# A change to a kernel

A Trainium2 kernel in raw Bass. Each change is traced through the code before it is run; then its result is given, and at the end why.

## The inputs

From the reference program:

~~~python
D_MODEL = 1024
BATCH = 1
SEQ = 256
DEPTH = 1
DEC_BATCH = 1
DEC_SEQ = 256
PAST_LEN = 128
N_MOD = 6
D_SGU = D_MODEL
CHUNK = 128
SGU_HEADS = D_SGU // 128
SGU_HEAD_DIM = D_SGU // SGU_HEADS
D_POOL = D_MODEL
POOL_WINDOWS = (2, 4, 8, 16)
POOL_GROUPS = len(POOL_WINDOWS)
POOL_GROUP_DIM = D_POOL // POOL_GROUPS
N_BRANCH = 2
D_IN = 2 * D_SGU + D_POOL + N_BRANCH * D_MODEL
N_GROUPS = 4
EXPERTS_PER_GROUP = 8
N_EXPERTS = N_GROUPS * EXPERTS_PER_GROUP
TOP_K = 2
D_EXPERT = D_MODEL // 2
EXPERT_BLOCK = 128
ALPHA = (2.0 * DEPTH) ** 0.25
BETA = (8.0 * DEPTH) ** -0.25
LN_EPS = 1e-5
kernel_name = "hybrid_sgu_pool_hmoe_encoder"
_drawn_inputs = setup_inputs
def setup_inputs(seed: int = 0) -> dict:
    key = jax.random.key(seed)
    ks = jax.random.split(key, 32)
    def nrm(k, shape, scale):
        return jax.random.normal(k, shape, jnp.float32) * scale
    L, D = DEPTH, D_MODEL
    return {
        "x_prompt": nrm(ks[0], (BATCH, SEQ, D), 1.0),
        "x_sample": nrm(ks[1], (DEC_BATCH, DEC_SEQ, D), 1.0),
        "c_prompt": nrm(ks[2], (BATCH, D), 1.0),
        "c_sample": nrm(ks[3], (DEC_BATCH, D), 1.0),
        "w_mod": nrm(ks[4], (L, D, N_MOD * D), 0.5 * D ** -0.5),
        "b_mod": nrm(ks[5], (L, N_MOD * D), 0.01),
        "w_in": nrm(ks[6], (L, D, D_IN), D ** -0.5),
        "b_in": nrm(ks[7], (L, D_IN), 0.01),
        "w_spatial": nrm(ks[8], (L, SGU_HEADS, CHUNK, CHUNK), CHUNK ** -0.5),
        "b_spatial": 1.0 + nrm(ks[9], (L, SGU_HEADS, CHUNK), 0.1),
        "sgu_g": 1.0 + nrm(ks[10], (L, D_SGU), 0.05),
        "sgu_b": nrm(ks[11], (L, D_SGU), 0.01),
        "w_pool": nrm(ks[12], (L, POOL_GROUPS, POOL_GROUP_DIM, POOL_GROUP_DIM), POOL_GROUP_DIM ** -0.5),
        "pool_scale": 1.0 + nrm(ks[13], (L, D_POOL), 0.05),
        "w_branch_a": nrm(ks[14], (L, D_SGU, D), D_SGU ** -0.5),
        "w_branch_b": nrm(ks[15], (L, D_POOL, D), D_POOL ** -0.5),
        "w_out": nrm(ks[16], (L, D, D), BETA * D ** -0.5),
        "ln1_g": 1.0 + nrm(ks[17], (L, D), 0.05),
        "ln1_b": nrm(ks[18], (L, D), 0.01),
        "w_router_group": nrm(ks[19], (L, D, N_GROUPS), D ** -0.5),
        "b_router_group": nrm(ks[20], (L, N_GROUPS), 0.01),
        "w_router_expert": nrm(ks[21], (L, D, N_EXPERTS), D ** -0.5),
        "b_router_expert": nrm(ks[22], (L, N_EXPERTS), 0.01),
        "w_exp_gate": nrm(ks[23], (L, N_EXPERTS, D, D_EXPERT), D ** -0.5),
        "w_exp_up": nrm(ks[24], (L, N_EXPERTS, D, D_EXPERT), D ** -0.5),
        "w_exp_down": nrm(ks[25], (L, N_EXPERTS, D_EXPERT, D), BETA * D_EXPERT ** -0.5),
        "ln2_g": 1.0 + nrm(ks[26], (L, D), 0.05),
        "ln2_b": nrm(ks[27], (L, D), 0.01),
    }
def setup_inputs(seed=0):
    import zlib
    import numpy as np
    out = dict(_drawn_inputs(seed))
    spreads = {}
    factors = {'b_mod': 8.0,
     'b_in': 8.0,
     'b_spatial': 8.0,
     'sgu_g': 22.994,
     'sgu_b': 64.0,
     'pool_scale': 8.0,
     'ln1_b': 5.219,
     'b_router_group': 57.491,
     'b_router_expert': 51.264,
     'ln2_b': 6.241}
    for name, (base, spread) in spreads.items():
        noise = np.random.default_rng([zlib.crc32(name.encode()), seed]).standard_normal(out[name].shape)
        drawn = base * np.exp(spread * noise) if base else spread * noise
        out[name] = __import__('jax').numpy.asarray(drawn.astype(out[name].dtype))
    for name, factor in factors.items():
        out[name] = (out[name] * factor).astype(out[name].dtype)
    return out
~~~

## The kernel

This version passes the check below. Parts that the changes do not touch are left out, as marked.

~~~python
import concourse.bass as bass
from concourse import mybir
from contextlib import ExitStack
from functools import partial
D = 1024
REQ = 2
SEQ = 256
TOK = REQ * SEQ
KC = D // 128
TILES = TOK // 128
HALF = 64
D_IN = 5 * D
NEXP = 32
NGRP = 4
EPG = NEXP // NGRP
DE = D // 2
FC = DE // 128
CAP = 64
# ... lines 19 to 23 left out
ALPHA = 2.0 ** 0.25
# ... lines 25 to 32 left out
def hybrid_encoder(nc, x_prompt, x_sample, c_prompt, c_sample, w_mod, b_mod, w_in, b_in, w_spatial,
# ... lines 34 to 42 left out
    with ctx:
        base = (nc.sbuf_base + 63) // 64 * 64
        def at(name, shape, dt, off):
            return nc.alloc_sbuf_tensor_at(name, shape, dt, offset=base + off)
        def sem(name):
            return ctx.enter_context(nc.semaphore(name))
        K = 1024
        SLOT = 48 * K
        R0 = 3 * SLOT
        S0 = R0 + 16 * K
        gate_w = [at(f"gate_w{s}", [128, KC, DE], f32, s * SLOT) for s in range(3)]
        up_w = [at(f"up_w{s}", [128, KC, DE], f32, s * SLOT + 16 * K) for s in range(3)]
        down_w = [at(f"down_w{d}", [128, FC, D], f32, d * SLOT + 32 * K) for d in range(2)]
        h2_hi = [at(f"h2_hi{i}", [128, KC, 128], f32r, 2 * SLOT + (32 + 4 * i) * K) for i in range(TILES)]
# ... lines 57 to 93 left out
        res = at("res", [128, TILES, D], f32, R0)
# ... lines 95 to 107 left out
        tab = at("tab", [1, 2, NEXP + 1], i32, S0 + 2528)
        slots = at("slots", [128, CAP], f32, S0 + 2816)
        next_slots = at("next_slots", [128, CAP], f32, S0 + 2048)
        T0 = S0 + 9728
# ... lines 112 to 131 left out
        h2 = [at(f"h2_{i}", [128, KC, 128], f32, T0 + o) for i, o in enumerate((12288, 16384, 20480, 8192))]
        h2_lo = [at(f"h2_lo{i}", [128, KC, 128], f32r, T0 + o) for i, o in enumerate((12288, 16384, 20480, 8192))]
# ... lines 134 to 145 left out
        prod = at("prod", [128, 2, TILES, NEXP], f32, T0 + 4480)
        rounds = at("rounds", [128, 5, NEXP], f32, T0 + 1536)
        before_m = at("before_m", [128, 4, 128], bf16, T0 + 512)
        request_m = at("request_m", [128, 2, 128], bf16, T0 + 5504)
        slot_tmp = at("slot_tmp", [128, 2, CAP], f32, T0 + 3456)
        assert Q0 + 3936 + base <= nc.sbuf_usable_end
# ... lines 152 to 163 stand in the diff
        x_t_x = at("x_t_x", [128, 2, 4, CAP], f32, T0)
        yout_x = at("yout_x", [128, 512], f32, T0 + 4096)
        B = [ctx.enter_context(nc.psum_tensor(f"bank{i}", [128, 512], f32)) for i in range(8)]
# ... lines 167 to 202 left out
        pe_rt = sem("pe_rt")
# ... lines 204 to 220 left out
        pe_out = sem("pe_out")
        dve_mean = sem("dve_mean")
        dve_h2t = sem("dve_h2t")
        act_rt = sem("act_rt")
        act_res = sem("act_res")
# ... lines 226 to 246 left out
        dve_m = sem("dve_m")
        dve_mlo = sem("dve_mlo")
# ... lines 249 to 255 stand in the diff
        act_sel = sem("act_sel")
        pool_pad = sem("pool_pad")
        pool_c = sem("pool_c")
        pool_win = sem("pool_win")
        e_gu = [sem(f"e_gu{s}") for s in range(3)]
        e_half = sem("e_half")
# ... lines 262 to 264 left out
        m_sem = {n: sem("e_" + n) for n in ("sl", "xs", "xr", "xtr", "xt", "gum", "silu", "hid", "htr", "ht", "ym", "yo")}
        x_sem = {n: sem("x_" + n) for n in ("sl", "xs", "xr", "xtr", "xt", "gum", "silu", "hid", "htr", "ht", "ym", "yo")}
        dve_selx = sem("dve_selx")
        f_g = [sem(f"f_g{i}") for i in range(TILES)]
        gum_half = sem("gum_half")
        sp_go = sem("sp_go")
# ... lines 271 to 299 left out
            def sync(self):
                self.e.wait_ge(self.s, self.n)
# ... lines 302 to 304 left out
        def unit_source(u):
            seg, half = u // 2, u % 2
# ... lines 307 to 309 left out
            else:
                src = win_cols(seg, half)
# ... lines 312 to 315 left out
        def gate_src(w, e):
            return w[0, bass.ds(e, 1), :, :].rearrange("a (p k) n -> p (a k) n", p=128)
        def columns_of(e, kc):
# ... lines 319 to 324 stand in the diff
        def _(sp):
            def load_unit(u):
                if u >= 2:
                    sp.wait_ge(dve_wlo, 4 * (u - 1))
                sp.dma_start(raw[:, u % 2, :, :], unit_source(u)).then_inc(s_w[u % 2], 16)
            def load_mod(m):
                sp.wait_ge(pe_mod, m - 1)
                sp.dma_start(modraw[:, m % 2, :, :], mod_source(m)).then_inc(s_m[m % 2], 16)
            for r, x in enumerate((x_prompt, x_sample)):
                sp.dma_start(xin[:, 2 * r:2 * r + 2, :], x[0, :, :].rearrange("(i p) d -> p i d", p=128)).then_inc(s_x[r], 16)
            for m in range(KC):
                if m == 6:
                    sp.dma_start(raw[:, 0, :, 0:256], unit_source(0)[:, :, 0:256]).then_inc(s_wfirst, 16)
                sp.dma_start(modraw0[m][:, :, :], mod_source(m)).then_inc(s_m0[m], 16)
            sp.dma_start(raw[:, 0, :, 256:512], unit_source(0)[:, :, 256:512]).then_inc(s_w[0], 16)
# ... lines 340 to 363 left out
            sp.wait_ge(pe_rt, 2 * TILES)
            load_down(1, 1)
            def next_gate_up(e, s):
                done = sp.value_load(tab[0:1, 1, bass.ds(e - 2, 1)], min_val=0, max_val=16)
                sp.wait_ge(m_sem["gum"], e - 2)
                sp.sem_inc(sp_go, 1)
                sp.wait_ge(x_sem["gum"], done + 1)
                sp.sem_inc(sp_go, 1)
                load_gate_up(e, s)
            def next_down(e, d):
                done = sp.value_load(tab[0:1, 1, bass.ds(e - 1, 1)], min_val=0, max_val=16)
                sp.wait_ge(m_sem["ym"], e - 1)
                sp.sem_inc(sp_go, 1)
                sp.wait_ge(x_sem["ym"], done + 1)
# ... lines 378 to 396 stand in the diff
                next_gate_up(e, e % 3)
                next_down(e, e % 2)
            for i, written, count in ((0, pool_f, 1), (2, f_o, 2), (1, pool_f, 2)):
                sp.wait_ge(written, count)
                for r, y in enumerate((y_prompt, y_sample)):
                    sp.dma_start(y[0, HALF * i:HALF * i + HALF, :], y_second[i][HALF * r:HALF * r + HALF, :]).then_inc(s_out, 16)
            sp.wait_ge(f_o, 4)
            last = TILES - 1
            sp.dma_start(y_prompt[0, HALF * last:HALF * last + HALF, :], y_second[last][0:HALF, :]).then_inc(s_out, 16)
            sp.wait_ge(s_out, 32 * TILES)
        @block.gpsimd
        def _(pool):
# ... lines 409 to 417 left out
            for kc in H_POOL:
                for r in range(REQ):
                    half = slice(SEQ * r, SEQ * r + SEQ)
# ... lines 421 to 487 left out
            for r in range(REQ):
                pool.dma_start(scale2_bc[HALF * r:HALF * r + HALF, :],
# ... lines 490 to 495 stand in the diff
                pool.dma_start(round_y[bass.ds(row, rows), 0:512], y[0:rows, :]).then_inc(done, 16)
                pool.dma_start(round_y[bass.ds(row, rows), 512:1024], y[64:64 + rows, :]).then_inc(done, 16)
            def turns_of(e):
                more = pool.value_load(tab[0:1, 0, bass.ds(e, 1)], min_val=0, max_val=7)
                first = pool.value_load(tab[0:1, 1, bass.ds(e, 1)], min_val=0, max_val=FURTHER)
                return more, first
            def further_rounds(e, more, first):
                def store_further(r):
                    turn = pool.snap(e + 1 + first + r)
                    pool.wait_ge(x_sem["yo"], first + r + 2)
                    pool.sem_inc(pool_go, 1)
# ... lines 507 to 515 left out
                pool.wait_ge(m_sem["yo"], e + 1)
# ... lines 517 to 540 left out
        def _(pe):
            def mm(out, lhsT, rhs, start=True, stop=True):
                return pe.matmul(out, lhsT, rhs, start=start, stop=stop, skip_group_check=True)
# ... lines 544 to 559 left out
            for i in range(TILES):
# ... lines 561 to 563 left out
                for kc in range(KC):
                    bank = B[2 * (i % 2) + kc // 4]
# ... lines 566 to 625 left out
            def pooled(g):
# ... lines 627 to 634 left out
                for o in range(2):
                    cols = slice(128 * o, 128 * o + 128)
# ... lines 637 to 687 left out
            def out_half(i, c):
                bank = B[2 * (i % 2) + c]
# ... lines 690 to 759 left out
            def count(first, last, lhsT, src, start=False, stop=False):
# ... lines 761 to 763 left out
            count(0, 4, nothing, 0, start=True)
            count(0, 3, before, 1)
            for back in range(1, TILES):
                count(back, 3, behind, 1)
                count(0, 3 - back, ahead, 1 + back)
            for i in range(TILES):
                x = count(4, 4, every, 1 + i, stop=(i == TILES - 1))
            x.then_inc(pe_lg, 1)
# ... lines 772 to 786 stand in the diff
                return x
            def x_transposes(rows, bank, chunks=range(4)):
# ... lines 789 to 801 stand in the diff
                pe.sem_inc(pe_go, 1)
                view = hd[CAP:128, :].rearrange("c (p f) -> c f p", f=FC)
                for fc in range(FC):
                    x = pe.transpose(bank[:, CAP * fc:CAP * fc + CAP], view[:, fc, :], ident[CAP:128, CAP:128])
                x.then_inc(sm["htr"], 1)
            def down(ht, d, bank, chunks):
                for fc in chunks:
# ... lines 809 to 826 stand in the diff
                        x = mm(B[2][:, 256 * (kc % 2):256 * (kc % 2) + 256], piece[i][:, kc, :], sel_group[:, i, :, :].rearrange("p a s -> p (a s)"),
# ... lines 828 to 842 stand in the diff
                pe.wait_ge(e_dn[d], 16 * (e // 2 + 1))
                if e == 0:
                    pe.wait_ge(act_rt, 2 * TILES + 1)
                else:
# ... lines 847 to 890 stand in the diff
                    pair_begun(n)
                if e == NEXP - 2:
                    pe.wait_ge(act_res, 1)
# ... lines 894 to 896 left out
                main_transposes(e)
# ... lines 898 to 903 left out
            def other_turns_ended(e):
                ahead = pe.value_load(tab[0:1, 1, e:e + 1], min_val=0, max_val=FURTHER)
                pe.wait_ge(x_sem["yo"], ahead + 1)
                pe.sem_inc(pe_go, 1)
            def expert(e):
# ... lines 909 to 912 left out
                main_gate_up(e)
                joined_again(pe, f"pe_{e}")
            def turns_of(e):
                more = pe.value_load(tab[0:1, 0, bass.ds(e, 1)], min_val=0, max_val=7)
# ... lines 917 to 923 stand in the diff
                selected(sel_x, B[7], 1).then_inc(x_sem["xs"], 1)
            def further_columns(turns):
                pe.wait_ge(x_sem["xr"], turns + 1)
                x_transposes(x_rows_x, B[6]).then_inc(x_sem["xtr"], 1)
            def further_column(kc):
                return x_t_x[:, kc // 4, kc % 4, :]
            def further_gate_up(e, turns):
                pe.wait_ge(x_sem["xt"], turns + 1)
                gate_up(further_column, e % 3, B[4], x_sem)
            def further_transposes(turns):
                pe.wait_ge(x_sem["hid"], turns + 1)
                h_transposes(sg_hid, B[7], x_sem)
            def further_down(e, turns):
                pe.wait_ge(x_sem["ht"], turns + 1)
                down(hid_t_x, e % 2, B[5], range(FC)).then_inc(x_sem["ym"], 1)
            def further_round(e, turns):
                further_selected(turns, x_sem["sl"], turns + 1)
# ... lines 941 to 944 left out
            def with_further(e):
# ... lines 946 to 955 left out
                if e > 2:
                    main_down(e - 1)
                for n in pairs[1:]:
                    pair_begun(n)
# ... lines 960 to 966 stand in the diff
                pe.wait_ge(e_dn[e % 2], 16 * (e // 2 + 1))
                further_down(e, first)
# ... lines 969 to 971 left out
                if e == NEXP - 1:
                    pe.wait_ge(act_res, 1)
# ... lines 974 to 977 left out
            def residual(i, c):
                mm(sums[i][c][:, :], ident, res[:, i, 512 * c:512 * c + 512], start=True, stop=False)
            def last_rows(i):
                for c in range(2):
                    rows = slice(CAP * c, CAP * c + CAP)
                    x = mm(sums[i][c][:, :], last_t[rows, i, :], yout[1][rows, :], start=False, stop=True)
# ... lines 984 to 999 stand in the diff
            residual(0, 0)
            residual(0, 1)
            main_transposes(NEXP - 1)
            main_down(NEXP - 1)
            pe.wait_ge(act_sel, 1)
            pe.wait_ge(m_sem["yo"], NEXP)
# ... lines 1006 to 1024 left out
        def _(act):
            def copy(out, in_, scale=1.0):
                return act.activation(out, in_, ACT.Copy, scale=scale)
# ... lines 1028 to 1052 left out
            for kc in H_ORDER:
                if kc == H_ORDER[0]:
                    act.wait_ge(dve_aff, 1)
                    for r in range(REQ):
                        x = act.activation(h_hi[:, kc, SEQ * r:SEQ * r + SEQ], n_t[:, kc, SEQ * r:SEQ * r + SEQ], ACT.Identity,
                                           scale=scale1p[:, kc, r:r + 1], bias=mod_t[:, 0, kc, r:r + 1])
# ... lines 1059 to 1088 left out
            def pool_evac(g):
                for o in range(2):
# ... lines 1091 to 1093 left out
                    act.activation(g32[o][:, :], MX[o][:, :], ACT.Copy,
                                   scale=pcol[:, 40 + 2 * g + o:41 + 2 * g + o]).then_inc(act_pt, 1)
# ... lines 1096 to 1186 left out
            def chunk_order(i):
                act.wait_ge(dve_h2, i + 1)
                copy(h2[i][:, :, :], z_row[i % 2][:, :].rearrange("t (p k) -> t k p", k=KC)).then_inc(act_h2, 1)
# ... lines 1190 to 1200 left out
                h2_columns(2, hb, (B[2], B[3]))
            deviation2(3)
# ... lines 1203 to 1208 stand in the diff
            act.wait_ge(dve_st, 3)
# ... lines 1210 to 1227 stand in the diff
            def hid_columns(sm, bank, ht, n):
# ... lines 1229 to 1235 stand in the diff
            act.sem_inc(x_sem["yo"], 1)
            def turns_of(e):
                more = act.value_load(tab[0:1, 0, bass.ds(e, 1)], min_val=0, max_val=7)
                first = act.value_load(tab[0:1, 1, bass.ds(e, 1)], min_val=0, max_val=FURTHER)
                return more, first
            def further_rows(turns):
                act.wait_ge(x_sem["xs"], turns + 1)
                copy(x_rows_x[0:CAP, :], B[6][0:CAP, :])
                copy(x_rows_x[CAP:128, :], B[7][CAP:128, :]).then_inc(x_sem["xr"], 1)
            def further_round(turns):
                further_rows(turns)
# ... lines 1247 to 1253 stand in the diff
                    act.wait_ge(pe_sel, 1)
                    copy(last_t[:, :, :].rearrange("p i n -> p (i n)"), B[2][:, :]).then_inc(act_sel, 1)
            def columns_ended(e):
                hid_columns(m_sem, B[3], hid_t, e)
                for n in pairs_selected(e):
                    pair_columns(n)
            def with_further(e):
# ... lines 1261 to 1264 left out
                gate_silu(x_sem, B[4], sg_hid, first, 1)
                hid_columns(x_sem, B[7], hid_t_x, first)
                with act.If(more > 1):
# ... lines 1268 to 1289 stand in the diff
                if e > 2:
# ... lines 1291 to 1298 stand in the diff
            act.activation(fin[:, 4, 0:1], eps_col[:, :], ACT.Sqrt).then_inc(act_sq, 1)
            def second_scaled(i):
                act.wait_ge(f_g[i], 32)
                copy(y_second[i][:, :], y_second[i][:, :], scale=route_w[:, 1, i:i + 1]).then_inc(f_s, 1)
# ... lines 1303 to 1307 left out
            def deviation(i):
# ... lines 1309 to 1311 left out
                act.activation(fin[:, 4, i:i + 1], fin[:, 3, i:i + 1], ACT.Sqrt, bias=eps_col[:, :], scale=1.0 / D).then_inc(act_sq, 1)
            sums = ((B[6], B[7]), (B[2], B[4]), (B[0], B[3]), (B[1], B[5]))
            def normed(i):
                act.wait_ge(f_nb, 1)
                for c in range(2):
                    act.activation(sums[i][c][:, :], y_first[i][:, 512 * c:512 * c + 512], ACT.Identity,
                                   scale=fin[:, 6, i:i + 1], bias=fin[:, 8, i:i + 1]).then_inc(f_u, 1)
# ... lines 1319 to 1329 left out
            last = TILES - 1
# ... lines 1331 to 1338 left out
        def _(dve):
# ... lines 1340 to 1390 left out
            def modulated(kc):
                for r in range(REQ):
                    half = slice(SEQ * r, SEQ * r + SEQ)
# ... lines 1394 to 1464 left out
            for n in range(8):
# ... lines 1466 to 1475 left out
                if n == 3:
                    dve.wait_ge(dve_row, 2)
                    for j in range(2):
                        rows = modrow[32 * j:32 * j + 2, 2, :]
# ... lines 1480 to 1645 left out
            dve.tensor_tensor(q1[:, 11, :], q1[:, 13, :], q1[:, 10, :], ALU.subtract).then_inc(dve_st, 1)
# ... lines 1647 to 1651 left out
            def slots_by_tile(w):
                return slots[:, :].rearrange("p (a n) -> p a n", a=1).broadcast_to([128, w, CAP])
            def chosen_pair(out, columns):
                return dve.tensor_tensor(out[:, :, :, :],
                                         slots[:, :].rearrange("p (i a s) -> p i a s", i=1, a=1).broadcast_to([128, TILES, 2, CAP]),
                                         columns.rearrange("p a (i s) -> p i a s", s=1).broadcast_to([128, TILES, 2, CAP]), ALU.is_equal)
            def chosen_rows(out, column):
                return dve.tensor_tensor(out, slots_by_tile(TILES),
# ... lines 1660 to 1667 stand in the diff
                link(dve.tensor_tensor(prod[:, :, :, :], onehot[:, :, :, :],
                                       place[:, :, :].rearrange("p (a i) n -> p a i n", a=1).broadcast_to([128, 2, TILES, NEXP]), ALU.mult))
# ... lines 1670 to 1672 left out
            dve.wait_ge(act_rt, 2 * TILES + 1)
            link(dve.tensor_reduce(q1[:, 14, :], q1[:, 2:6, :].rearrange("p g i -> p i g"), AX.X, ALU.add))
            dve.wait_ge(act_rt, 2 * TILES + 2)
# ... lines 1676 to 1701 left out
            def columns_in(xt, bank):
                return dve.tensor_copy(xt, bank[:, :].rearrange("p (k c s) -> p c k s", k=4, c=2))
# ... lines 1704 to 1727 left out
                dve.wait_ge(x_sem["yo"], turns + 1)
                dve.wait_ge(dve_gx, 6 * turns + 2)
                chosen_pair(sel_x, column.rearrange("p (a i) -> p a i", a=1).broadcast_to([128, 2, TILES])).then_inc(x_sem["sl"], 1)
            def further_columns(turns):
                dve.wait_ge(x_sem["xtr"], turns + 1)
                columns_in(x_t_x[:, :, :, :], B[6]).then_inc(x_sem["xt"], 1)
            def further_gate(e, turns):
                dve.tensor_scalar(side[:, 0, 3:4], n0[:, e:e + 1], -0.5, None, ALU.is_gt).then_inc(dve_gx, 1)
                dve.tensor_scalar(side[:, 1, 3:4], n0[:, e:e + 1], -0.5, None, ALU.is_le).then_inc(dve_gx, 1)
                dve.wait_ge(x_sem["yo"], turns + 1)
                dve.wait_ge(x_st, 32 * turns + 16)
                gate_of_slots(yout_x, dve_gx, 6 * turns + 4, side[:, 0, 3:4], side[:, 1, 3:4])
            def further_hidden(turns):
                dve.wait_ge(x_sem["silu"], turns + 1)
                dve.tensor_tensor(sg_hid[CAP:128, :], B[4][CAP:128, :], sg_hid[0:CAP, :], ALU.mult).then_inc(x_sem["hid"], 1)
            def further_out(turns):
                dve.wait_ge(x_sem["ym"], turns + 2)
                dve.tensor_tensor(yout_x[:, :], B[5][:, :], yout_x[:, :], ALU.mult).then_inc(x_sem["yo"], 1)
            def further_round(e, turns):
                further_chosen(e, turns)
                further_columns(turns)
                further_gate(e, turns)
# ... lines 1750 to 1756 stand in the diff
                                  ALU.is_equal).then_inc(m_sem["sl"], 1)
            def sides(e):
                w = min(3, NEXP - e)
                dve.tensor_scalar(side[:, 0, 0:w], n0[:, e:e + w], -0.5, None, ALU.is_gt).then_inc(dve_g, 1)
# ... lines 1761 to 1767 stand in the diff
                    dve.wait_ge(y_st[s], 16 * (e // 3))
                gate_of_slots(yout[s], dve_g, 2 * (e // 3 + 1) + 2 * e, side[:, 0, s:s + 1], side[:, 1, s:s + 1])
            def next_group(e):
                if e % 4 == 3 and e + 5 < NEXP:
                    chosen_group(e + 5)
            def out_rows(e):
                s = e % 3
                dve.wait_ge(m_sem["ym"], e + 1)
                dve.tensor_tensor(yout[s][:, :], B[1][:, :], yout[s][:, :], ALU.mult).then_inc(m_sem["yo"], 1)
# ... lines 1777 to 1782 left out
                dve.wait_ge(m_sem["yo"], e + 1)
# ... lines 1784 to 1793 left out
            def with_further(e):
# ... lines 1795 to 1799 left out
                dve.wait_ge(dve_selx, e)
                further_counted(e)
                dve.wait_ge(dve_gx, 6 * first + 2)
                dve.sem_inc(x_sem["sl"], 1)
                further_gate(e, first)
                further_hidden(first)
                further_out(first)
                with dve.If(more > 1):
# ... lines 1808 to 1842 stand in the diff
                parted(dve, f"dve_{e}", more)
                if e > 2:
# ... lines 1845 to 1852 stand in the diff
            sums = ((B[6], B[7]), (B[2], B[4]), (B[0], B[3]), (B[1], B[5]))
            def joined(i):
# ... lines 1855 to 1963 left out
~~~

## The check

Each version is built for the chip and then run in the instruction-level simulator with its race detector on. The run must end, and the outputs must be finite and agree with the reference within bounds. A version can fail by a data race, a semaphore race, a deadlock, NaN or inf, wrong values, a read of memory that it has not written, or a refusal by the build. The simulator fills memory that was never written with NaN and refuses most reads of bytes that still belong to an earlier tile.

## Change 1, to the kernel above

~~~diff
--- before.py
+++ after.py
@@ -152,12 +152,14 @@
         x_by_expert = at("x_by_expert", [128, 4, KC, CAP], f32, T0 + 24576)
         x_by_pair = at("x_by_pair", [128, 4, 4, 2, CAP], f32, T0 + 24576)
         x_rows = at("x_rows", [128, 512], f32, S0 + 5632)
+        x_rows_b = at("x_rows_b", [128, 512], f32, S0 + 3584)
         hid_t = at("hid_t", [128, FC, CAP], f32, S0 + 512)
         sel = at("sel", [128, TILES, 2, CAP], f32r, T0 + 32768)
         sel_group = at("sel_group", [128, TILES, 4, CAP], f32r, T0 + 32768)
         slot_of = at("slot_of", [128, NEXP, TILES], f32, S0 + 1536)
         hid_t_x = at("hid_t_x", [128, FC, CAP], f32, T0)
         sg_hid = at("sg_hid", [128, DE], f32, T0 + 36864)
+        sg_second = at("sg_second", [128, DE], f32, T0 + 34816)
         sel_x = at("sel_x", [128, TILES, 2, CAP], f32r, T0)
         yout = [at(f"yout{i}", [128, 512], f32, o) for i, o in enumerate((T0 + 2048, S0 + 3584, S0 + 5632))]
         x_rows_x = at("x_rows_x", [128, 512], f32, T0)
@@ -249,7 +251,8 @@
         dve_h2 = sem("dve_h2")
         act_h2 = sem("act_h2")
         act_h2hi = sem("act_h2hi")
-        dve_h2lo = sem("dve_h2lo")
+        pool_h2hi = sem("pool_h2hi")
+        pool_h2lo = sem("pool_h2lo")
         dve_rt = sem("dve_rt")
         dve_sel = sem("dve_sel")
         pe_sel = sem("pe_sel")
@@ -319,6 +322,10 @@
             if e // 4 % 2 == 0:
                 return x_by_expert[:, e % 4, kc, :]
             return x_by_pair[:, kc // 2, e % 4, kc % 2, :]
+        def gate_bank(e):
+            return B[2] if e == 1 else B[0]
+        def hid_of(e):
+            return sg_second if e == 1 else sg_hid
         def pairs_selected(e):
             return {2: (0, 1), 3: (2, 3)}.get(e, (e,) if 4 <= e < NEXP - 4 else ())
         @block.sync
@@ -378,19 +385,19 @@
                 sp.sem_inc(sp_go, 1)
                 load_down(e, d)
             sp.wait_ge(dve_rt, 2)
-            for e in range(3, NEXP - 2):
-                if e == 3:
-                    done = sp.value_load(tab[0:1, 1, 1:2], min_val=0, max_val=16)
-                    for first, freed, loaded in ((0, gum_half, e_half), (2, m_sem["gum"], e_gu[0])):
-                        sp.wait_ge(freed, 1)
-                        sp.sem_inc(sp_go, 1)
-                        sp.wait_ge(x_sem["gum"], done + 1)
-                        sp.sem_inc(sp_go, 1)
-                        for tile, w in ((gate_w[0], w_exp_gate), (up_w[0], w_exp_up)):
-                            for k in (first, first + 4):
-                                sp.dma_start(tile[:, k:k + 2, :], gate_src(w, 3)[:, k:k + 2, :]).then_inc(loaded, 16)
-                else:
-                    next_gate_up(e, e % 3)
+            done = sp.value_load(tab[0:1, 1, 1:2], min_val=0, max_val=16)
+            for half, freed, loaded in ((slice(0, KC // 2), gum_half, e_half), (slice(KC // 2, KC), m_sem["gum"], e_gu[0])):
+                sp.wait_ge(freed, 1)
+                sp.sem_inc(sp_go, 1)
+                sp.wait_ge(x_sem["gum"], done + 1)
+                sp.sem_inc(sp_go, 1)
+                for tile, w in ((gate_w[0], w_exp_gate), (up_w[0], w_exp_up)):
+                    sp.dma_start(tile[:, half, :], gate_src(w, 3)[:, half, :]).then_inc(loaded, 16)
+            next_gate_up(4, 1)
+            next_down(2, 0)
+            next_down(3, 1)
+            for e in range(5, NEXP - 2):
+                next_gate_up(e, e % 3)
                 next_down(e - 1, (e - 1) % 2)
             next_down(29, 1)
             for e in (30, 31):
@@ -490,6 +497,15 @@
                                mod_rows_d[1, r, :, :].rearrange("c n -> (c n)").partition_broadcast(HALF)).then_inc(s_mod2, 16)
                 pool.dma_start(shift2_bc[HALF * r:HALF * r + HALF, :],
                                mod_rows_d[2, r, :, :].rearrange("c n -> (c n)").partition_broadcast(HALF)).then_inc(s_mod2, 16)
+            pool.wait_ge(pe_out, 2 * TILES)
+            for i in range(TILES):
+                if i < 2:
+                    pool.wait_ge(act_h2, i + 1)
+                    pool.tensor_copy(h2_hi[i][:, :, :], h2[i][:, :, :]).then_inc(pool_h2hi, 1)
+                    pool.wait_ge(pool_h2hi, i + 1)
+                else:
+                    pool.wait_ge(act_h2hi, i - 1)
+                pool.tensor_tensor(h2_lo[i][:, :, :], h2[i][:, :, :], h2_hi[i][:, :, :].bitcast(f32), ALU.subtract).then_inc(pool_h2lo, 1)
             pool.wait_ge(dve_rt, 2)
             def store(y, turn, done, rows):
                 row = turn * CAP
@@ -772,15 +788,8 @@
             for i in range(TILES):
                 x = mm(B[6][:, 256:256 + NEXP], first_half, both[:, 1 + i, :], start=(i == 0), stop=(i == TILES - 1))
             x.then_inc(pe_lg, 1)
-            def selected_alone(a, bank, chunks):
-                cols = slice(128 * chunks.start, 128 * chunks.stop)
-                for i in range(TILES):
-                    for c in range(2):
-                        piece = h2[i][:, 4 * c + chunks.start:4 * c + chunks.stop, :].rearrange("p k n -> p (k n)")
-                        x = mm(bank[CAP * c:CAP * c + CAP, cols], sel[:, i, a, :].bitcast(f32), piece, start=(i == 0), stop=(i == TILES - 1))
-                return x
-            def selected(chosen, bank, c):
-                for i in range(TILES):
+            def selected(chosen, bank, c, tiles=range(TILES)):
+                for i in tiles:
                     for piece in (h2_hi, h2_lo):
                         x = mm(bank[:, :], chosen[:, i, :, :].rearrange("p a s -> p (a s)"), piece[i][:, 4 * c:4 * c + 4, :].rearrange("p k n -> p (k n)"),
                                start=(i == 0 and piece is h2_hi), stop=(i == TILES - 1 and piece is h2_lo))
@@ -789,13 +798,15 @@
                 for k in chunks:
                     x = pe.transpose(bank[:, 128 * k:128 * k + 128], rows[:, 128 * k:128 * k + 128], ident)
                 return x
-            def gate_up(xt, s, bank, sm, halves=None, order=range(KC), half_done=None):
-                for n, kc in enumerate(order):
-                    if halves is not None and n == KC // 2:
+            def gate_up(xt, s, bank, sm, halves=None, half_done=None, ahead_of=None):
+                for kc in range(KC):
+                    if ahead_of is not None and kc == ahead_of[0]:
+                        ahead_of[1]()
+                    if halves is not None and kc == KC // 2:
                         pe.wait_ge(*halves)
-                    mm(bank[0:CAP, :], xt(kc), gate_w[s][:, kc, :], start=(n == 0), stop=(n == KC - 1))
-                    x = mm(bank[CAP:128, :], xt(kc), up_w[s][:, kc, :], start=(n == 0), stop=(n == KC - 1))
-                    if half_done is not None and n == KC // 2 - 1:
+                    mm(bank[0:CAP, :], xt(kc), gate_w[s][:, kc, :], start=(kc == 0), stop=(kc == KC - 1))
+                    x = mm(bank[CAP:128, :], xt(kc), up_w[s][:, kc, :], start=(kc == 0), stop=(kc == KC - 1))
+                    if half_done is not None and kc == KC // 2 - 1:
                         x.then_inc(half_done, 1)
                 x.then_inc(sm["gum"], 1)
             def h_transposes(hd, bank, sm):
@@ -809,18 +820,9 @@
                     mm(bank[0:CAP, :], ht[:, fc, :], down_w[d][:, fc, 0:512], start=(fc == 0), stop=(fc == FC - 1))
                     x = mm(bank[CAP:128, :], ht[:, fc, :], down_w[d][:, fc, 512:1024], start=(fc == 0), stop=(fc == FC - 1))
                 return x
-            def select_next(e):
-                if e == 0:
-                    pe.wait_ge(m_sem["sl"], 2)
-                    selected_alone(1, B[2], slice(0, 4)).then_inc(m_sem["xs"], 1)
-                elif e == 1:
-                    pe.wait_ge(dve_h2lo, TILES)
-                    pe.wait_ge(m_sem["sl"], 3)
-                    selected(sel, B[2], 0).then_inc(m_sem["xs"], 1)
-                    selected(sel, B[4], 1).then_inc(m_sem["xs"], 1)
-            def next_columns(e):
-                pe.wait_ge(m_sem["xr"], e + 3)
-                x_transposes(x_rows, B[2]).then_inc(m_sem["xtr"], 1)
+            def first_columns(half):
+                pe.wait_ge(m_sem["xr"], half + 1)
+                x_transposes((x_rows, x_rows_b)[half], B[4 + half]).then_inc(m_sem["xtr"], 1)
             def chunk_selected(kc, tiles):
                 for i in tiles:
                     for piece in (h2_hi, h2_lo):
@@ -828,15 +830,15 @@
                                start=(i == 0 and piece is h2_hi), stop=(i == TILES - 1 and piece is h2_lo))
                 return x
             def pair_begun(n):
-                pe.wait_ge(m_sem["sl"], 4 + n // 4)
-                pe.wait_ge(m_sem["xt"], 5 + n)
+                pe.wait_ge(m_sem["sl"], 3 + n // 4)
+                pe.wait_ge(m_sem["xt"], 4 + n)
                 chunk_selected(2 * (n % 4), range(TILES))
                 chunk_selected(2 * (n % 4) + 1, range(2))
             def pair_ended(n):
                 chunk_selected(2 * (n % 4) + 1, range(2, TILES)).then_inc(m_sem["xs"], 1)
             def main_transposes(e):
                 pe.wait_ge(m_sem["hid"], e + 1)
-                h_transposes(sg_hid, B[3], m_sem)
+                h_transposes(hid_of(e), B[3], m_sem)
             def main_down(e):
                 d = e % 2
                 pe.wait_ge(m_sem["ht"], e + 1)
@@ -847,44 +849,54 @@
                     pe.wait_ge(m_sem["yo"], e)
                 down(hid_t, d, B[1], range(FC // 2))
                 if e == 1:
-                    pe.wait_ge(m_sem["xr"], 5)
+                    pe.wait_ge(m_sem["xr"], 4)
                     x_transposes(x_rows, B[4]).then_inc(m_sem["xtr"], 1)
                 down(hid_t, d, B[1], range(FC // 2, FC)).then_inc(m_sem["ym"], 1)
             def gate_up_landed(e):
                 s = e % 3
                 if e == 3:
-                    pe.wait_ge(e_half, 64)
-                pe.wait_ge(e_gu[s], 32 * (e // 3 + 1) + (32 if s == 0 and e >= 3 else 0))
+                    pe.wait_ge(e_half, 32)
+                pe.wait_ge(e_gu[s], 32 * (e // 3 + 1))
             def main_gate_up(e):
                 s = e % 3
                 last = e == NEXP - 1
                 if last:
-                    pe.wait_ge(e_half, 96)
+                    pe.wait_ge(e_half, 64)
                 else:
                     gate_up_landed(e)
                 if e == 0:
                     pe.wait_ge(m_sem["xt"], 1)
-                    gate_up(partial(columns_of, e), s, B[0], m_sem, halves=(m_sem["xt"], 2), order=(0, 1, 4, 5, 2, 3, 6, 7), half_done=gum_half)
+                    gate_up(partial(columns_of, e), s, gate_bank(e), m_sem, halves=(m_sem["xt"], 2), half_done=gum_half, ahead_of=(2, partial(first_columns, 1)))
+                elif e == 1:
+                    pe.wait_ge(m_sem["xt"], 2)
+                    gate_up(partial(columns_of, e), s, gate_bank(e), m_sem, ahead_of=(KC // 2, partial(main_transposes, 0)))
                 else:
-                    pe.wait_ge(m_sem["xt"], 3 if e == 1 else 5 + 4 * (e // 4))
-                    gate_up(partial(columns_of, e), s, B[0], m_sem, halves=(e_gu[s], 32 * (e // 3 + 1)) if last else None)
+                    pe.wait_ge(m_sem["xt"], 4 + 4 * (e // 4))
+                    gate_up(partial(columns_of, e), s, gate_bank(e), m_sem, halves=(e_gu[s], 32 * (e // 3 + 1)) if last else None)
                 if last:
                     pe.wait_ge(dve_sel, 6)
                     for i in range(TILES):
                         x = pe.transpose(B[2][:, 128 * i:128 * i + 128], sel_last[:, i, :, :].rearrange("p a c -> p (a c)"), ident)
                     x.then_inc(pe_sel, 1)
-            def first_experts(e):
-                main_gate_up(e)
-                select_next(e)
-                main_transposes(e)
-                next_columns(e)
-                main_down(e)
-                if e == 0:
-                    pe.wait_ge(dve_rt, 2)
+            def turns_in_place(e):
                 more, first = turns_of(e)
                 with pe.If(more > 0):
                     with pe.Fori(0, more) as r:
                         further_round(e, pe.snap(first + r))
+            def first_experts():
+                main_gate_up(0)
+                main_gate_up(1)
+                main_down(0)
+                pe.wait_ge(dve_rt, 2)
+                turns_in_place(0)
+                pe.wait_ge(m_sem["sl"], 2)
+                selected(sel, B[4], 0).then_inc(m_sem["xs"], 1)
+                selected(sel, B[0], 1).then_inc(m_sem["xs"], 1)
+                main_transposes(1)
+                pe.wait_ge(m_sem["xr"], 3)
+                x_transposes(x_rows, B[2]).then_inc(m_sem["xtr"], 1)
+                main_down(1)
+                turns_in_place(1)
             def rest(e):
                 pairs = pairs_selected(e)
                 for n in pairs[0:1]:
@@ -917,7 +929,7 @@
                 first = pe.value_load(tab[0:1, 1, bass.ds(e, 1)], min_val=0, max_val=16)
                 return more, first
             def further_selected(turns, chosen, count):
-                pe.wait_ge(dve_h2lo, TILES)
+                pe.wait_ge(pool_h2lo, TILES)
                 pe.wait_ge(x_sem["yo"], turns + 1)
                 pe.wait_ge(chosen, count)
                 selected(sel_x, B[6], 0)
@@ -960,7 +972,7 @@
                     pair_ended(n)
                 gate_up_landed(e)
                 if e == NEXP - 1:
-                    pe.wait_ge(e_half, 96)
+                    pe.wait_ge(e_half, 64)
                 further_gate_up(e, first)
                 main_gate_up(e)
                 further_transposes(first)
@@ -984,16 +996,16 @@
                 x.then_inc(f_z, 1)
             pe.wait_ge(act_h2, TILES)
             mm(B[0][:, 0:256], ident, cst[:, 0:256])
+            pe.wait_ge(pool_h2lo, TILES)
             pe.wait_ge(m_sem["sl"], 1)
-            for h in range(2):
-                selected_alone(0, B[2 + h], slice(2 * h, 2 * h + 2)).then_inc(m_sem["xs"], 1)
-            for h in range(2):
-                pe.wait_ge(m_sem["xr"], h + 1)
-                x_transposes(x_rows, B[4 - 2 * h], range(2 * h, 2 * h + 2)).then_inc(m_sem["xtr"], 1)
+            selected(sel, B[2], 0).then_inc(m_sem["xs"], 1)
+            selected(sel, B[3], 1, range(2))
+            pe.wait_ge(act_rt, 2 * TILES + 1)
+            first_columns(0)
+            selected(sel, B[3], 1, range(2, TILES)).then_inc(m_sem["xs"], 1)
             pe.sem_inc(x_sem["ym"], 1)
             pe.sem_inc(x_sem["gum"], 1)
-            for e in range(2):
-                first_experts(e)
+            first_experts()
             for e in range(2, NEXP):
                 expert(e)
             other_turns_ended(NEXP)
@@ -1203,6 +1215,9 @@
             chunk_order(2)
             h2_columns(3, 0, (B[4], B[5]))
             chunk_order(3)
+            for i in (2, 3):
+                act.wait_ge(act_h2, i + 1)
+                copy(h2_hi[i][:, :, :], h2[i][:, :, :]).then_inc(act_h2hi, 1)
             act.wait_ge(pe_lg, TILES + 1)
             copy(gate2_half[0][:, :], B[5][:, :])
             copy(gate2_half[1][:, :], B[1][:, :]).then_inc(act_rt, 1)
@@ -1210,18 +1225,14 @@
             act.activation(q1[:, 2:6, :].rearrange("p k i -> p (k i)"), q1[:, 6:10, :].rearrange("p k i -> p (k i)"), ACT.Exp).then_inc(act_rt, 1)
             act.wait_ge(dve_st, 4)
             act.activation(q1[:, 12, :], q1[:, 11, :], ACT.Exp).then_inc(act_rt, 1)
-            def rows_in(count, bank):
-                act.wait_ge(m_sem["xs"], count)
-                copy(x_rows[:, :], bank[:, :]).then_inc(m_sem["xr"], 1)
-            for h in range(2):
-                act.wait_ge(m_sem["xs"], h + 1)
-                copy(x_rows[:, 256 * h:256 * h + 256], B[2 + h][:, 256 * h:256 * h + 256]).then_inc(m_sem["xr"], 1)
-            for h in range(2):
-                act.wait_ge(m_sem["xtr"], h + 1)
-                copy(x_by_expert[:, 0, :, :].rearrange("p (c k) s -> p c k s", c=2)[:, :, 2 * h:2 * h + 2, :],
-                     B[4 - 2 * h][:, 256 * h:256 * h + 256].rearrange("p (k c s) -> p c k s", k=2, c=2)).then_inc(m_sem["xt"], 1)
+            def columns_in(xt, bank):
+                return copy(xt, bank[:, :].rearrange("p (k c s) -> p c k s", k=4, c=2))
+            for half, rows in enumerate((x_rows, x_rows_b)):
+                act.wait_ge(m_sem["xs"], half + 1)
+                copy(rows[:, :], B[2 + half][:, :]).then_inc(m_sem["xr"], 1)
+                act.wait_ge(m_sem["xtr"], half + 1)
+                columns_in(x_by_expert[:, 0:2, 4 * half:4 * half + 4, :], B[4 + half]).then_inc(m_sem["xt"], 1)
             act.activation(fin[:, 4, 0:1], eps_col[:, :], ACT.Silu)
-            copy(res[:, :, :], res[:, :, :], scale=ALPHA).then_inc(act_res, 1)
             def gate_silu(sm, bank, sgb, n, ones):
                 act.wait_ge(sm["gum"], n + ones + 1)
                 act.activation(sgb[0:CAP, :], bank[0:CAP, :], ACT.Silu).then_inc(sm["silu"], 1)
@@ -1229,7 +1240,7 @@
                 act.wait_ge(sm["htr"], n + 1)
                 copy(ht[:, :, :].rearrange("p f c -> p (f c)"), bank[:, 0:FC * CAP]).then_inc(sm["ht"], 1)
             def pair_columns(n):
-                act.wait_ge(m_sem["xs"], 6 + n)
+                act.wait_ge(m_sem["xs"], 5 + n)
                 p = n % 4
                 out = x_by_pair[:, p, :, :, :] if n // 4 % 2 == 0 else x_by_expert[:, :, 2 * p:2 * p + 2, :]
                 copy(out, B[2][:, :].rearrange("p (c a s) -> p a c s", c=2, a=4)).then_inc(m_sem["xt"], 1)
@@ -1247,7 +1258,7 @@
                 gate_silu(x_sem, B[4], sg_hid, turns, 1)
                 hid_columns(x_sem, B[7], hid_t_x, turns)
             def main_silu(e):
-                gate_silu(m_sem, B[0], sg_hid, e, 0)
+                gate_silu(m_sem, gate_bank(e), hid_of(e), e, 0)
                 if e == NEXP - 1:
                     for j, row in enumerate((ln2_g, ln2_b)):
                         act.dma_start(ln2_bc[:, j, :], row[0, :].partition_broadcast(128)).then_inc(s_ln2, 16)
@@ -1268,22 +1279,25 @@
                     with act.Fori(1, more) as r:
                         further_round(act.snap(first + r))
                 main_silu(e)
-            def first_experts(e):
-                if e == 0:
-                    act.wait_ge(dve_rt, 2)
-                main_silu(e)
-                rows_in(e + 3, B[2])
-                hid_columns(m_sem, B[3], hid_t, e)
-                if e == 0:
-                    for i in range(TILES):
-                        copy(h2_hi[i][:, :, :], h2[i][:, :, :]).then_inc(act_h2hi, 1)
-                else:
-                    act.wait_ge(m_sem["xtr"], 4)
-                    rows_in(5, B[4])
+            def turns_in_place(e):
                 more, first = turns_of(e)
                 with act.If(more > 0):
                     with act.Fori(0, more) as r:
                         further_round(act.snap(first + r))
+            def first_experts():
+                act.wait_ge(dve_rt, 2)
+                main_silu(0)
+                copy(res[:, :, :], res[:, :, :], scale=ALPHA).then_inc(act_res, 1)
+                hid_columns(m_sem, B[3], hid_t, 0)
+                main_silu(1)
+                turns_in_place(0)
+                act.wait_ge(m_sem["xs"], 3)
+                copy(x_rows[:, :], B[4][:, :]).then_inc(m_sem["xr"], 1)
+                hid_columns(m_sem, B[3], hid_t, 1)
+                act.wait_ge(m_sem["xs"], 4)
+                act.wait_ge(m_sem["xtr"], 3)
+                copy(x_rows[:, :], B[0][:, :]).then_inc(m_sem["xr"], 1)
+                turns_in_place(1)
             def expert(e):
                 more = act.value_load(tab[0:1, 0, bass.ds(e, 1)], min_val=0, max_val=7)
                 parted(act, f"act_{e}", more)
@@ -1291,8 +1305,7 @@
                     columns_ended(e - 1)
                 main_silu(e)
                 joined_again(act, f"act_{e}")
-            for e in range(2):
-                first_experts(e)
+            first_experts()
             for e in range(2, NEXP):
                 expert(e)
             columns_ended(NEXP - 1)
@@ -1660,8 +1673,7 @@
                                          slot_of[:, column, :].rearrange("p (i a) -> p i a", a=1).broadcast_to([128, TILES, CAP]), ALU.is_equal)
             link(dve.scalar_tensor_tensor(out=slot_of[:, :, :], in0=B[7][:, 0:NEXP * TILES].rearrange("p (i n) -> p n i", i=TILES), scalar=1.0,
                                           in1=both[:, 1:, :].rearrange("p i n -> p n i"), op0=ALU.add, op1=ALU.mult))
-            for a in range(2):
-                chosen_rows(sel[:, :, a, :], a).then_inc(m_sem["sl"], 1)
+            chosen_pair(sel, slot_of[:, 0:2, :]).then_inc(m_sem["sl"], 1)
             def positions(first_rows, out):
                 link(dve.tensor_tensor(place[:, :, :], B[7][:, 0:NEXP * TILES].rearrange("p (i n) -> p i n", i=TILES),
                                        first_rows.rearrange("p (a n) -> p a n", a=1).broadcast_to([128, TILES, NEXP]), ALU.add))
@@ -1750,7 +1762,7 @@
                 further_hidden(turns)
                 further_out(turns)
             def chosen_group(first):
-                dve.wait_ge(m_sem["xs"], 1 + first)
+                dve.wait_ge(m_sem["xs"], first)
                 dve.tensor_tensor(sel_group[:, :, :, :],
                                   slots[:, :].rearrange("p (i a s) -> p i a s", i=1, a=1).broadcast_to([128, TILES, 4, CAP]),
                                   slot_of[:, first:first + 4, :].rearrange("p a (i s) -> p i a s", s=1).broadcast_to([128, TILES, 4, CAP]),
@@ -1761,7 +1773,7 @@
                 dve.tensor_scalar(side[:, 1, 0:w], n0[:, e:e + w], -0.5, None, ALU.is_le).then_inc(dve_g, 1)
             def hidden(e):
                 dve.wait_ge(m_sem["silu"], e + 1)
-                dve.tensor_tensor(sg_hid[CAP:128, :], B[0][CAP:128, :], sg_hid[0:CAP, :], ALU.mult).then_inc(m_sem["hid"], 1)
+                dve.tensor_tensor(hid_of(e)[CAP:128, :], gate_bank(e)[CAP:128, :], hid_of(e)[0:CAP, :], ALU.mult).then_inc(m_sem["hid"], 1)
             def gate_rows(e):
                 s = e % 3
                 if e >= 3:
@@ -1808,35 +1820,33 @@
                     with dve.Fori(1, more) as r:
                         further_round(e, dve.snap(first + r))
                 hidden(e)
-            def first_experts(e):
-                if e == 0:
-                    hidden(e)
-                    dve.wait_ge(dve_rt, 2)
-                    dve.wait_ge(act_rt, 2 * TILES + 1)
-                    ch.sync()
-                    sides(e)
-                    gate_rows(e)
-                    dve.wait_ge(m_sem["xtr"], 3)
-                    columns_in(x_by_expert[:, 1, :, :].rearrange("p (c k) s -> p c k s", c=2), B[2]).then_inc(m_sem["xt"], 1)
-                    chosen_pair(sel, slot_of[:, 2:4, :]).then_inc(m_sem["sl"], 1)
-                    for i in range(TILES):
-                        dve.wait_ge(act_h2hi, i + 1)
-                        dve.tensor_tensor(h2_lo[i][:, :, :], h2[i][:, :, :], h2_hi[i][:, :, :].bitcast(f32), ALU.subtract).then_inc(dve_h2lo, 1)
-                    out_rows(e)
-                else:
-                    dve.tensor_scalar(next_slots[:, :], slots[:, :], float(CAP), None, ALU.add).then_inc(dve_selx, 1)
-                    hidden(e)
-                    dve.wait_ge(m_sem["yo"], e)
-                    gate_rows(e)
-                    for half, bank in enumerate((B[2], B[4])):
-                        dve.wait_ge(m_sem["xtr"], 4 + half)
-                        columns_in(x_by_expert[:, 2:4, 4 * half:4 * half + 4, :], bank).then_inc(m_sem["xt"], 1)
-                    chosen_group(4)
-                    out_rows(e)
+            def turns_in_place(e):
                 more, first = turns_of(e)
                 with dve.If(more > 0):
                     with dve.Fori(0, more) as r:
                         further_round(e, dve.snap(first + r))
+            def first_experts():
+                dve.wait_ge(m_sem["xs"], 2)
+                chosen_pair(sel, slot_of[:, 2:4, :]).then_inc(m_sem["sl"], 1)
+                hidden(0)
+                dve.wait_ge(dve_rt, 2)
+                dve.wait_ge(act_rt, 2 * TILES + 1)
+                ch.sync()
+                sides(0)
+                gate_rows(0)
+                hidden(1)
+                out_rows(0)
+                turns_in_place(0)
+                dve.tensor_scalar(next_slots[:, :], slots[:, :], float(CAP), None, ALU.add).then_inc(dve_selx, 1)
+                dve.wait_ge(m_sem["yo"], 1)
+                gate_rows(1)
+                for half, bank in enumerate((B[2], B[4])):
+                    dve.wait_ge(m_sem["xtr"], 3 + half)
+                    columns_in(x_by_expert[:, 2:4, 4 * half:4 * half + 4, :], bank).then_inc(m_sem["xt"], 1)
+                dve.wait_ge(m_sem["htr"], 2)
+                chosen_group(4)
+                out_rows(1)
+                turns_in_place(1)
             def expert(e):
                 more = dve.value_load(tab[0:1, 0, bass.ds(e, 1)], min_val=0, max_val=7)
                 further_ahead(e)
@@ -1845,8 +1855,7 @@
                     rows_ended(e - 1)
                 hidden(e)
                 joined_again(dve, f"dve_{e}")
-            for e in range(2):
-                first_experts(e)
+            first_experts()
             dve.wait_ge(m_sem["yo"], 2)
             for e in range(2, NEXP):
                 expert(e)
~~~

### Trace

1. The diff, hunk by hunk.
 - `x_rows_b` (S0+3584, 2048 B, the bytes of `yout[1]`) and `sg_second` (T0+34816, 2048 B) are added.
 - `dve_h2lo` gives way to `pool_h2hi` and `pool_h2lo`.
 - `gate_bank` (B[2] for e=1) and `hid_of` are added.
 - SP: expert 3's weights load in contiguous halves; the loop's first trips are unrolled with a new order.
 - Pool builds `h2_hi[0..1]` and every `h2_lo`.
 - PE: `selected` gains `tiles`, `gate_up` gains `ahead_of`, `selected_alone` goes; xs, xt, sl, xr and e_half counts change; `first_experts` is one straight sequence.
 - ACT: `h2_hi[2..3]` are made early, first rows and columns are reworked, `res` scaling moves.
 - DVE: `chosen_pair` for experts 0 and 1, `chosen_group` threshold, new `first_experts`.

2. Overlays by bytes. `sel` holds 4*2*64*4 = 2048 B, T0+32768 to 34816. `sel_group` holds 4096 B, up to 36864, so it covers all of `sg_second`; `sg_hid` starts at 36864. Does `chosen_group(4)` overwrite live data? It waits `m_sem["xs"]` >= 4, after the last `sel` read, and `dve.wait_ge(m_sem["htr"], 2)` precedes it, after the transposes of `sg_second`. Closed by those two lines.

3. `x_rows_b` against `yout[1]`. PE's last read is `first_columns(1)`, xtr 2, inside gate_up(0). `gate_rows(1)` comes after `dve.wait_ge(m_sem["yo"], 1)`; yo 1 needs ym 1, which PE raises after xtr 2. Ordered. What else holds S0+3584 or T0+26624 during routing is in omitted lines; nothing printed conflicts.

4. h2 split. Pool, i=0: waits `pe_out` 8 and `act_h2` 1, copies, waits its own `pool_h2hi` 1, subtracts. That wait also meets the Trainium skill's warning that consecutive Pool instructions are no barrier between cores. i=2 waits `act_h2hi` 1, i=3 waits 2; ACT raises exactly two. `h2_lo[i]` has the same address as `h2[i]`: who still reads `h2`? ACT's copies are covered by `act_h2hi`. Could PE's router transposes read it? ACT runs `h2_columns(3, 0, ...)` before `chunk_order(3)` in order, so tile 3's transposes cannot depend on `h2[3]`. `selected_alone`, the other reader, is gone. Both operands are SBUF, which Pool may access.

5. The first selection. PE waits `pool_h2lo` 4 and sl 1. `chosen_pair(sel, slot_of[:, 0:2, :])` supplies both experts, 128 output rows. B[2] gives xs 1. `selected(sel, B[3], 1, range(2))` starts at i=0, the second call stops at i=3, and the transposes between go to B[4], another bank. `act_rt` 9 comes before B[4] and B[5] are reused. ACT issues `gate2_half` from B[5] ahead of the Exp; the seventh `h2_columns` increment is not printed, yet DVE waits 9 for the first Exp's output, so 9 means that Exp and lies after the copy. Closed.

6. Expert 0. ACT: xs 1, `x_rows`, xr 1, xtr 1, xt 1; then xs 2, `x_rows_b`, xr 2, xtr 2 from B[5], xt 2. PE gate_up(0) runs kc 0 and 1 on xt 1, at kc=2 waits xr 2 and transposes to B[5], at kc=4 waits xt 2. xr 2 does not depend on gum, so no cycle. Columns 0 to 3 are c=0: indices match.

7. Expert 1. gate_up(1) uses B[2], whose reader finished at xr 1. At kc=4 it waits hid 1 and transposes to B[3], freed at xr 2. Does hid 1 depend on gum 2? ACT main_silu(0) needs gum 1 and `dve_rt` 2; DVE needs xs 2, then silu 1. No. ACT takes htr 1 to ht 1, then gum 2 to silu 2. DVE `hidden(1)` precedes `out_rows(0)`, and ym 1 needs ht 1, `e_dn[0]` 16 and `act_rt` 9. No loop.

8. Further rounds for expert 0 use B[4] to B[7] and `sg_hid`. ACT has passed htr 1, so `sg_hid` is free; B[4] and B[5] were read by xt 2. All three engines reach `turns_in_place(0)` without needing a later event.

9. Experts 2 and 3. DVE writes sl 2 after xs 2. PE: B[4] gives xs 3; B[0], released by hid 1, gives xs 4; hid 2, then B[3], htr 2; xr 3, then B[2], xtr 3, with B[2] released by hid 2. main_down(1) needs ht 2 and yo 1; xr 4 needs xs 4 and xtr 3 on ACT, both earlier. B[4] is rewritten after xr 3. `hid_t` is rewritten after htr 2, and the Trainium skill says that matmuls start and complete in program order, so down(0) has read it. DVE takes xtr 3 and 4 to xt 3 and 4.

10. Counts. Pair n waits xt 4+n and raises xs 5+n; `pair_columns(n)` waits 5+n. Group 4 is sl 3, group 8 is sl 4 and waits xs 8 = 4+4. Expert 4 needs xt 8, expert 31 needs xt 32 = 4+28 pairs. xt is raised by ACT (1, 2), DVE (3, 4), then ACT; the xtr chain and PE's xt 4 wait order these turns.

11. SP. Expert 3: first half on `gum_half`, which kc=3 raises, two DMAs, `e_half` 32; second half 32 on `e_gu[0]`, total 64 = 32*(3//3+1). Expert 31 then needs 64, consistent with the earlier 96. `next_gate_up(4, 1)` now precedes `next_down(2, 0)`: it needs gum 2 and expert 1's rounds, which use slots already loaded. No deadlock.

12. After the prologue, gate_up(2) writes B[0], read by ACT at xr 4, which PE waited for. Pair 0 writes B[2] after xt 4. `yout[2]` shares `x_rows`; DVE passed xtr 4. `act_res` is still raised once, far ahead of its readers.

13. No fault is found. The riskiest new access is Pool's in-place `h2_lo` over `h2`; `pool.wait_ge(act_h2hi, i - 1)`, `pool_h2hi` and PE's `pool_h2lo` wait close it. The remaining doubt is the omitted allocations under the buffers now written earlier. The forecast is a pass.

Verdict before the run: it passes the check (chance of passing: 75 in 100).

### Result

The version failed with a data race.

~~~text
RaceCondition: Single-core race (core 0)
WRITE(h2_lo0_163) without proper synchronization with prior op READ(h2_0_159) which is PE instruction #1796, but this WRITE is only synchronized with PE instructions through #1795.
Prior Instruction I-4989 :  PE Matmult wait:S[act_h2]>=1 out=[dt.float32@bank4_set:[[512, 128], [1, 128]]] in=[dt.float32@cst_121_set:[[608, 128], [1, 128]], dt.float32@h2_0_159_set:[[1024, 128], [1, 128]]] start_tensor_calc=True stop_tensor_calc=True is_transpose=True tile_size=(128, 128) tile_position=(0, 0) 
Current Instruction I-1452 :  PL TensorTensor wait:S[pool_h2hi]>=1 out=[dt.float32r@h2_lo0_163_set:[[1024, 128], [1, 1024]]] in=[dt.float32@h2_0_159_set:[[1024, 128], [1, 1024]], dt.float32@h2_hi0_57_set:[[1024, 128], [1, 1024]]] op=AluOpType.subtract  update:S[pool_h2lo]++1
~~~

## Trying a fix

Step 4 asked about this access and wrongly dismissed it. Instruction I-4989, PE #1796, transposes `h2_0_159` into `bank4` after `act_h2` 1. Pool's I-1452 writes `h2_lo0_163` over those bytes but has seen PE only through #1795, likely by `pe_out`. `act_h2` and `pool_h2hi` order no PE read. A repair needs a PE event later than the transposes. `pe_lg` at `TILES + 1`, which ACT already awaits, likely follows all four tiles' logits; one wait before each subtraction covers every `h2_lo`.

~~~diff
--- before.py
+++ after.py
@@ -506,4 +506,5 @@
                 else:
                     pool.wait_ge(act_h2hi, i - 1)
+                pool.wait_ge(pe_lg, TILES + 1)
                 pool.tensor_tensor(h2_lo[i][:, :, :], h2[i][:, :, :], h2_hi[i][:, :, :].bitcast(f32), ALU.subtract).then_inc(pool_h2lo, 1)
             pool.wait_ge(dve_rt, 2)
~~~

The overwrite now follows a PE increment behind the router's transposes, while the `h2_hi` copies stay early. PE raises the printed `pe_lg` counts before it waits for `pool_h2lo`, so no cycle is added. The earlier `pe_lg` increments are in left-out lines, so their meaning is inferred. The larger risk is a second fault that this one hid, such as an overlay under `x_rows_b`, `sg_second` or the early `h2_hi` tiles. Chance of passing: 72 in 100.

The patched version passed the check.

The run reports no race with `pe_lg` at `TILES + 1` before every subtraction; the patched version was not run on a chip. The wait cures the fault but adds more order than needed: tile 0 needs only its own transposes finished. The try's sentence that the `h2_hi` copies stay early does not hold for tile 1: Pool issues that copy after the subtraction of tile 0, so it now stands behind the `pe_lg` wait too. The copy of tile 0 on Pool and those of tiles 2 and 3 on ACT come before any wait for that count. The try inferred the meaning of the earlier `pe_lg` increments from left-out lines, so the place of `TILES + 1` behind all the transposes rests on them and on the passing run.

## Why change 1 failed

The rule is write after read: `h2` and `h2_lo` share their bytes, T0+12288 for tile 0, so the write must wait for an event raised after the last read. The message reports the rule's breach. Before the change DVE subtracted after `dve.wait_ge(m_sem["xtr"], 3)`, a PE event far behind these transposes.

On a chip it is a hazard too: the Trainium skill's architecture page says engines run in parallel and calls unsynchronised access to the same memory real. Whether the bytes would be overwritten in time is not run.

The trace in hindsight. Step 4 asked the right question, then closed it with ACT's order, `h2_columns(3, 0, ...)` before `chunk_order(3)`. The meaning of the first argument was assumed, and a conclusion about tile 3 was stretched to every tile.

The printed code gave a test that needs no knowledge of `h2_columns`. `chunk_order` raises `act_h2` when `h2[i]` becomes readable, and Pool overwrote tile 0 after that and `pe_out`, with no wait on a PE event shown to follow a read released by `act_h2`; the lines that raise `pe_out` are left out. `pe_lg` and `pe_rt`, PE counts that ACT and SP await, were printed and absent from Pool's new loop.

Step 13 repeats the error. It named the in-place write as the riskiest access, but the waits that it quotes do not close it for tile 0: Pool waits for `act_h2hi` only from tile 2 on, `pool_h2hi` 1 is raised by Pool's own copy after `act_h2` 1, and PE's wait on `pool_h2lo` orders later PE reads, not earlier ones. The deadlock and count steps agree with the patched version passing.

To carry over. When an in-place overwrite moves to another engine or an earlier time, list every engine that reads the old contents and find, for each, what orders the overwrite after that read, directly or through other engines; a semaphore that only says the data became ready releases reader and overwriter together.
